# RWKV-7 time-mixing layer with a chunked state recurrence

A Trainium2 kernel in Tile, and a series of changes to it. Each change is traced through the code, then its result is given.

The kernel computes one RWKV-7 time-mixing layer in blocks of 256 tokens and chunks of 32. Its first part runs the projections as matmuls of split F32R operands and stores per-chunk matrices in `sm_d`, `bt_d` and `pl_d`. The recurrence reloads the first two into the rings `stat` (4 tiles) and `dk` (4), loads `vc_d` into the ring `xs` (3), and for each chunk `r_state`, `r_u`, `r_d` and `r_y` issue TensorE matmuls whose PSUM results ScalarE or VectorE moves out. Between these, `tail` normalises and gates each 128-token tile, transposes it through a single PSUM slot, and queues the output matmuls `mm` in `dense`. Inside `manual_schedule` the compute engines keep the order of the code, while Tile adds the semaphores and the waits for slots.

## The inputs

The reference program's inputs, by name, type and shape:

~~~text
x: float32 [1, 2048, 1024]
l0_norm: float32 [1024]
l0_mu: float32 [6, 1024]
l0_w_in: float32 [1024, 4224]
l0_w_up: float32 [64, 1024]
l0_w0: float32 [1024]
l0_a_up: float32 [64, 1024]
l0_a0: float32 [1024]
l0_k_k: float32 [1024]
l0_k_a: float32 [1024]
l0_r_k: float32 [16, 64]
l0_gn_w: float32 [1024]
l0_gn_b: float32 [1024]
l0_w_out: float32 [1024, 1024]
l1_norm: float32 [1024]
l1_w_in: float32 [1024, 6176]
l1_conv_w: float32 [4, 4096]
l1_conv_b: float32 [4096]
l1_dt_bias: float32 [32]
l1_a_log: float32 [32]
l1_d_skip: float32 [32]
l1_gnorm_w: float32 [2048]
l1_w_out: float32 [2048, 1024]
l2_norm: float32 [1024]
l2_w_in: float32 [1024, 4096]
l2_q_norm: float32 [64]
l2_k_norm: float32 [64]
l2_w_out: float32 [1024, 1024]
l3_norm: float32 [1024]
l3_mu: float32 [6, 1024]
l3_w_in: float32 [1024, 4256]
l3_w_up: float32 [64, 1024]
l3_w0: float32 [1024]
l3_a_up: float32 [64, 1024]
l3_a0: float32 [1024]
l3_k_k: float32 [1024]
l3_k_a: float32 [1024]
l3_r_k: float32 [16, 64]
l3_gn_w: float32 [1024]
l3_gn_b: float32 [1024]
l3_w_out: float32 [1024, 1024]
l3_v_up: float32 [32, 1024]
l3_v0: float32 [1024]
~~~

## The kernel

This version passes the check below. Parts that the changes do not touch are left out, as marked.

~~~python
import math
from collections import deque
from contextlib import ExitStack
import concourse.bass as bass
import concourse.tile as tile
from concourse import mybir
F32 = mybir.dt.float32
F32R = mybir.dt.float32r
I32 = mybir.dt.int32
BF16 = mybir.dt.bfloat16
AF = mybir.ActivationFunctionType
ALU = mybir.AluOpType
AX = mybir.AxisListType
PSUM = bass.MemoryType.PSUM
DRAM = bass.MemoryType.DRAM
P = 128
D = 1024
NCT = D // P
HEADS = 16
N = 64
NP = 8
L = 32
TB = 256
NC = TB // L
NORM_EPS = 1e-6
F, BG, EV, EV0, GWE, BNE, LOW, SLOW, FAST, INV, INVC = (2, 4), 1.6, (0, 0, 0), (0, 0, 0), 0, 0, 36, 0.7, 1.3, (8, 10), 0.5
LIM = 1.0
TURN = 1e-9
INL = (0, 0, 3, 3, 3, 0, 0, 0)
INA, INB = (0, 0, 0, 4, 3, 3, 3, 1), (0, 0, 4, 2, 2, 2, 0, 1)
PEE = mybir.EngineType.PE
MANUAL = {PEE, mybir.EngineType.DVE, mybir.EngineType.Activation, mybir.EngineType.Pool}
GN_EPS = 64e-5
PARAMS = ("norm", "mu_r", "mu_w", "mu_k", "mu_v", "mu_a", "mu_g", "w0", "a0", "k_k", "k_a", "r_k")
PI = {n: i for i, n in enumerate(PARAMS)}
def rwkv7_kernel(ctx, tc, a, T):
    nc = tc.nc
    NB = T // TB
    NT = T // P
    NCH = T // L
    mul, add, sub = ALU.mult, ALU.add, ALU.subtract
    def stt(out, in0, s, in1, op0, op1):
        return nc.vector.scalar_tensor_tensor(out=out, in0=in0, scalar=s, in1=in1, op0=op0, op1=op1)
    def tt(out, in0, in1, op):
        return nc.vector.tensor_tensor(out=out, in0=in0, in1=in1, op=op)
    def ts(out, in0, s1, s2, op0, op1=None):
        if op1 is None:
            nc.vector.tensor_scalar(out=out, in0=in0, scalar1=s1, scalar2=None, op0=op0)
        else:
            nc.vector.tensor_scalar(out=out, in0=in0, scalar1=s1, scalar2=s2, op0=op0, op1=op1)
    def act(out, in_, f, **k):
        nc.scalar.activation(out, in_, f, **k)
    cpool = ctx.enter_context(tc.tile_pool(name="cpool", bufs=1))
    dram = ctx.enter_context(tc.tile_pool(name="dram", bufs=1, space=DRAM))
    consts = cpool.tile([P, 192], F32, name="consts")
    nc.sync.dma_start(consts, a["consts"])
    ident = consts[:, 0:128]
    mask = consts[:, 128:192]
    prm = cpool.tile([P, len(PARAMS), NCT], F32, name="prm")
    nc.sync.dma_start(prm, a["params"])
    def pr(n, i):
        return prm[:, PI[n], i : i + 1]
    dprm = cpool.tile([P, 4, NCT], F32, name="dprm")
# ... lines 64 to 67 left out
    rstd = cpool.tile([P, NT], F32, name="rstd")
    v_d = dram.tile([T, D], F32, name="v_d")
    vc_d = dram.tile([T, D], F32, name="vc_d")
    g_d = dram.tile([T, D], F32, name="g_d")
    lo_d = [dram.tile([P, TB], F32, name=f"lo_d{b}") for b in range(NB)]
    up_d = dram.tile([NP, P, 2, P], F32, name="up_d")
    mkr_d = [dram.tile([P, 2, NCT, TB], F32, name=f"mkr_d{b}") for b in range(NB)]
    bn_d = [dram.tile([2, P, HEADS], F32, name=f"bn_d{b}") for b in range(NB)]
    wo_d = lambda p: mkr_d[2 + p // 4].rearrange("p k c t -> p (k c t)")[:, p % 4 * D : p % 4 * D + D]
    pl_d = [dram.tile([P, NC, NP], F32, name=f"pl_d{b}") for b in range(NB)]
    sm_d = [dram.tile([P, 2, NC, NP, 64], F32, name=f"sm_d{b}") for b in range(NB)]
    bt_d = [dram.tile([P, NC // 2, 2, NP, 64], F32, name=f"bt_d{b}") for b in range(NB)]
    def split(hi, lo, x, eng=None):
        nc.scalar.copy(hi, x)
        (eng or nc.vector).tensor_tensor(out=lo, in0=x, in1=hi.bitcast(F32), op=sub)
    def rsqrt(pool, out, x, shape, nm):
        y = pool.tile(shape, F32, name=nm + "y", tag="rq", bufs=3)
        t = pool.tile(shape, F32, name=nm + "t", tag="rq", bufs=3)
        h = pool.tile(shape, F32, name=nm + "h", tag="rq", bufs=3)
# ... lines 87 to 92 left out
    mixp = ctx.enter_context(tc.tile_pool(name="mixp", bufs=1))
    wpool = ctx.enter_context(tc.tile_pool(name="wpool", bufs=4 * NCT))
    def wtile(nm, shape, dt=F32R):
        return wpool.tile(shape, dt, name=nm, tag="w")
    def stager(pool, n, bufs, tag="stage"):
        def f(nm):
            return pool.tile([P, n], F32, name=nm, tag=tag, bufs=bufs)
        f.n, f.ahead = n, bufs
        return f
# ... lines 102 to 104 left out
        def load(i):
            st.append(stage(f"{nm}s{i}"))
            nc.sync.dma_start(st[i], src[i // k * P : (i // k + 1) * P, i % k * stage.n : (i % k + 1) * stage.n])
        def ahead(n):
            while len(st) < min(n, k * NCT):
                load(len(st))
        def step(i):
            ct, q = divmod(i, k)
            if q == 0:
                hi.append(wtile(f"{nm}h{ct}", [P, D]))
                lo.append(wtile(f"{nm}l{ct}", [P, D]))
            ahead(i + stage.ahead)
            sl = slice(q * stage.n, (q + 1) * stage.n)
            split(hi[ct][:, sl], lo[ct][:, sl], st[i], eng(i))
# ... lines 119 to 124 left out
        def ahead(n_):
            while len(st) < min(n_, NP * NCT // n):
                p, q = divmod(len(st), NCT // n)
                st.append(stage(f"{nm}s{len(st)}").rearrange("p (c n) -> p c n", n=P))
                nc.sync.dma_start(st[-1], src[n * P * q : n * P * (q + 1), p * P : (p + 1) * P].rearrange("(c p) n -> p c n", p=P))
        def step(i):
            p, q = divmod(i, NCT // n)
            if q == 0:
                hi.append(wtile(f"{nm}h{p}", [P, NCT, P]))
                lo.append(wtile(f"{nm}l{p}", [P, NCT, P]))
            ahead(i + stage.ahead)
            sl = slice(q * n, (q + 1) * n)
            split(hi[p][:, sl], lo[p][:, sl], st[i])
        ahead(stage.ahead)
        return ((lambda c, p: hi[p][:, c]), (lambda c, p: lo[p][:, c])), [lambda i=i: step(i) for i in range(NP * NCT // n)]
    def do(steps, lo=0, hi=1):
        for x in steps[int(lo * len(steps)) : int(hi * len(steps))]:
            x()
# ... lines 143 to 146 left out
        def step(x):
            raw = lo[:, x].bitcast(F32)
            nc.scalar.copy(hi[:, x], raw)
            (nc.gpsimd if pool and x % 2 else nc.vector).tensor_tensor(out=lo[:, x], in0=raw, in1=hi[:, x].bitcast(F32), op=sub)
        return [lambda x=x: step(x) for x in range(NCT)]
    def passes(lh, ll, rh, rl):
        for ct in range(NCT):
            for k, (x, y) in enumerate(((lh, rh), (lh, rl), (ll, rh))):
                yield x(ct), y(ct), ct == 0 and k == 0, ct == NCT - 1 and k == 2
    def gate(rows, ns, ps, pool, nm):
        go = pool.tile([P, 512], F32, name=f"go{nm}", tag="vo", bufs=3)
        act(go, ps, AF.Tanh, scale=0.5)
        stt(go, go, 1.0, ps, add, mul)
        nc.sync.dma_start(g_d[rows, ns], go)
    def urgent():
        return tc.high_priority(offset=100000)
    kv = lambda h: slice(64 * h, 64 * h + L)
    bu = lambda h: slice(64 * h + L, 64 * h + 2 * L)
    ca, cr = slice(0, L), slice(L, 2 * L)
    half = lambda h: slice(64 * h, 64 * h + 64)
    stat, dk, xs = [], [], []
    def load_c(ch):
        g, c = divmod(ch, NC)
        nc.sync.dma_start(stat[ch % len(stat)], sm_d[g][:, :, c])
        for h in range(2):
            nc.sync.dma_start(dk[ch % len(dk)][half(h), h], bt_d[g][half(c % 2), c // 2, h])
    def load_v(ch):
        x = xs[ch % len(xs)]
        for h in range(2):
            nc.gpsimd.memset(x[bu(h), h], 0.0)
            nc.sync.dma_start(x[kv(h), h],
                              vc_d[ch * L : (ch + 1) * L, 512 * h : 512 * h + 512].rearrange("t (p n) -> t p n", n=N))
    pls, bns, ys, misc, bank, evs, more = {}, {}, {}, [], [None] * 4, list(EV0), [None]
    first = [0]
    live = lambda w: misc[0][:, 256 * w : 256 * w + 256].rearrange("p (q n) -> p q n", q=4)
    def new_y(t):
        ys[t] = more[0](t)
    def load_g(g):
        o = 512 + 64 * (g % 2)
        pls[g] = misc[0][:, o : o + 64].rearrange("p (c e) -> p c e", e=NP)
        o = 640 + 32 * (g % 3)
        bns[g] = misc[0][:, o : o + 32].rearrange("p (c e) -> p c e", e=NP)
        for h in range(2):
            nc.sync.dma_start(pls[g][half(1 - h)], pl_d[g][half(h)])
            nc.sync.dma_start(bns[g][half(h)], bn_d[g].rearrange("q (c t) h -> t (q c) h", t=64)[:, :, NP * h : NP * h + NP])
    def ev(i, h):
        return nc.vector.tensor_copy if h < evs[i] else nc.scalar.copy
    def r_state(ch, w):
        st, x, y = stat[ch % len(stat)], xs[ch % len(xs)], bank[w][:, ch % 2]
        for p in range(4):
            for h in range(2):
                nc.tensor.matmul(y[half(h), p], st[:, h, 4 * w + p], x[:, h, 4 * w + p], start=(p == 0), stop=(p == 3),
                                 tile_position=(0, 64 * h))
        gs = live(w)
        with urgent():
            for h in range(2):
                nc.scalar.copy(gs[bu(h)], y[kv(h)])
    def r_u(ch, w):
        st, x, gs = stat[ch % len(stat)], xs[ch % len(xs)], live(w)
        for p in range(4):
            for h in range(2):
                rb = bu(h)
                nc.tensor.matmul(bank[2][rb, p], st[rb, h, 4 * w + p, ca], gs[rb, p], start=True, stop=True,
                                 tile_position=(rb.start, rb.start))
        with urgent():
            for h in range(2):
                ev(0, h)(x[bu(h), h, 4 * w : 4 * w + 4], bank[2][bu(h)])
    def r_d(ch, w):
        if ch + 1 == NCH:
            return
        d, x = dk[ch % len(dk)], xs[ch % len(xs)]
        dp = bank[3]
        for p in range(4):
            for h in range(2):
                nc.tensor.matmul(dp[half(1 - h), p], d[:, h, 4 * w + p], x[:, h, 4 * w + p], start=True, stop=True,
                                 tile_position=(0, 64 * (1 - h)))
        g, c = divmod(ch, NC)
        with urgent():
            for h in range(2):
                H = half(1 - h)
                tt(xs[(ch + 1) % len(xs)][H, h, 4 * w : 4 * w + 4], dp[H],
                   pls[g][H, c, 4 * w : 4 * w + 4, None].broadcast_to([64, 4, N]), mul)
    def r_y(ch, w):
        st, x, c = stat[ch % len(stat)], xs[ch % len(xs)], ch % 4
        for p in range(4):
            for h in range(2):
                rb = bu(h)
                nc.tensor.matmul(bank[w][rb, ch % 2, p], st[rb, h, 4 * w + p, cr], x[rb, h, 4 * w + p], start=False,
                                 stop=(p == 3), skip_group_check=True, tile_position=(rb.start, rb.start))
        t = ch // 4
        if c == 0 and w == 0:
            new_y(t)
        with urgent():
            for h in range(2):
                o = 64 * h + L * (c % 2)
                ev(2, h)(ys[t][o : o + L, c // 2, 4 * w : 4 * w + 4], bank[w][bu(h), ch % 2])
    def chunk(ch, state, fill):
        g, c = divmod(ch, NC)
        if c == 2 and g + 1 < NB:
            load_g(g + 1)
        r_state(ch, 0)
# ... lines 248 to 254 left out
            load_v(ch + 2)
        if ch + 3 < NCH:
            load_c(ch + 3)
        r_u(ch, 0)
        fill(1)
        r_state(ch, 1)
        state()
# ... lines 262 to 265 left out
        fill(3)
    dense, evacs, turned, served, al = deque(), deque(), set(), [0.0, 0.0], {}
    eng = lambda i: nc.gpsimd if i else nc.vector
    def fill(n):
        served[0] = min(served[0], 6) + n * (FAST if len(dense) > 2 * LOW else 1 if len(dense) > LOW else SLOW)
        while served[0] > 0 and dense:
            dense.popleft()[0]()
            served[0] -= 1
    def drain(key):
        while any(x[1] == key for x in dense):
            dense.popleft()[0]()
    def tail(t):
        y = ys.pop(t)
        b, q = t // 2, t % 2
        orow = slice(t * P, (t + 1) * P)
        bc = lambda z: z[:, :, None].broadcast_to([P, z.shape[1], N])
        bn = bns[b][:, 2 * q : 2 * q + 2]
        st, out = {}, []
        part = lambda c: (slice(None), c // 2, slice(4 * (c % 2), 4 * (c % 2) + 4))
        def step(us):
            return lambda fn: out.append((us, fn))
        def sml(nm):
            return al["sml"](f"{nm}{t}")
        def load_bonus(k):
            st["v", k] = v = al["v"](f"v{t}_{k}")
            r0 = t * P + 64 * k
            for h in range(2):
                nc.sync.dma_start(v[half(h)], v_d[r0 : r0 + 64, 512 * h : 512 * h + 512].rearrange("t (p n) -> t p n", n=N))
        def scale_bonus(k):
            nc.gpsimd.tensor_tensor(out=st["v", k], in0=st["v", k], in1=bc(bn[:, k]), op=mul)
        def square(c):
            st["sq", c] = al["sq"](f"sq{t}_{c}")
            act(st["sq", c], y[part(c)], AF.Square)
        @step(0.1)
        def _():
            st["var"], st["rst"] = sml("var"), sml("rst")
            load_bonus(0)
            load_bonus(1)
            square(0)
            square(1)
        for c in range(4):
            @step(0.4)
            def _(c=c):
                nc.vector.tensor_reduce(st["var"][part(c)], st["sq", c], AX.X, add)
                if c < 2:
                    square(c + 2)
# ... lines 312 to 314 left out
        def _():
            var = st["var"]
            st["rg"], st["rm"] = sml("g"), sml("m")
            ts(var, var, 1.0 / N, GN_EPS, mul, add)
            ts(st["rg"].bitcast(I32), var.bitcast(I32), -0.5, 1597463007.0, mul, add)
            rs_ts(var, var, -0.5, mul)
        for it in range(3):
            @step(al["newton"])
            def _(it=it):
                var, g, m = st["var"], st["rg"], st["rm"]
                rs_tt(m, g, g)
                rs_tt(m, m, var)
                rs_ts(m, m, 1.5, add)
                rs_tt(g if it < 2 else st["rst"], m, g)
        for k in range(2):
            out.append((0.1, lambda k=k: scale_bonus(k)))
        out.extend([(None, None), (0.6, lambda: None)] * al["wait"])
        def norm(c):
            x, i = y[part(c)], part(c)[2]
            tt(x, x, bc(st["rst"][part(c)]), mul)
            eng(GWE).tensor_tensor(out=x, in0=x, in1=al["gw"][:, i], op=mul)
        def bonus(c):
            x = y[part(c)]
            eng(BNE).tensor_tensor(out=x, in0=x, in1=st["v", c // 2][:, part(c)[2]], op=add)
        def gating(c):
            x, i = y[part(c)], part(c)[2]
            tt(x, x, al["gb"][:, i], add)
            tt(x, x, st["g", c // 2][:, i], mul)
        def transpose(k):
            if k == 0:
                drain(t - 2)
                st["oh"], st["ol"] = (al["o"](f"o{x}{t}") for x in "hl")
            else:
                turned.add(t)
            st["ps", k] = ps = al["yt"](f"yt{t}{k}")
            for j in range(4):
                nc.tensor.transpose(ps[:, j], y[:, k, 2 * j : 2 * j + 2].rearrange("p x n -> p (x n)"), ident)
        def load_gate(k):
            st["g", k] = g = al["gt"](f"gt{t}{k}")
            r0 = t * P + 64 * k
            for h in range(2):
                nc.sync.dma_start(g[half(h)], g_d[r0 : r0 + 64, 512 * h : 512 * h + 512].rearrange("t (p n) -> t p n", n=N))
        turn = lambda k: st["ps", k].rearrange("p j (h t) -> p h j t", h=2)
        four = lambda z, k: z[:, :, 64 * k : 64 * k + 64].rearrange("p (h j) t -> p h j t", h=2)
        def high(k):
            nc.scalar.copy(four(st["oh"], k), turn(k))
        def rest(k):
            tt(four(st["ol"], k), turn(k), four(st["oh"], k).bitcast(F32), sub)
        def load_x(n, q):
            o = n * 512 + q * 256
            st["x", n, q] = yp.tile([P, 256], F32, name=f"xr{t}{n}{q}", tag="xr", bufs=3)
            nc.sync.dma_start(st["x", n, q], a["x"][orow, o : o + 256])
        def mm(n, ct, k):
            ns = slice(n * 512, (n + 1) * 512)
            if ct == 0 and k == 0:
                while len(evacs) > 2:
                    evacs.popleft()[1]()
                st[n] = sps.tile([P, 512], F32, name=f"ops{t}{n}", tag="dense", bufs=3)
                load_x(n, 0)
                load_x(n, 1)
            ps, oh, ol = st[n], st["oh"], st["ol"]
            l, r = ((oh, wo[0]), (oh, wo[1]), (ol, wo[0]))[k]
            nc.tensor.matmul(ps, l[:, ct], r(ct, ns), start=(ct == 0 and k == 0), stop=(ct == NCT - 1 and k == 2))
            if ct == NCT - 1 and k == 2:
                evacs.append((0.4, lambda: store(n, 0)))
                evacs.append((0.4, lambda: store(n, 1)))
        def store(n, q):
            x, o = st["x", n, q], n * 512 + q * 256
            stt(x, st[n][:, q * 256 : q * 256 + 256], 0.5, x, mul, add)
            nc.sync.dma_start(a["out"][orow, o : o + 256], x)
        out.append((0.0, lambda: (load_gate(0), load_gate(1))))
        for c in range(4):
            out.append((0.7, lambda c=c: norm(c)))
            out.append((0.4, lambda c=c: bonus(c)))
            out.append((0.7, lambda c=c: gating(c)))
        cut = len(out)
        for k in range(2):
            out.extend([(None, None), (TURN, lambda k=k: transpose(k)), (None, None), (0, lambda k=k: high(k)), (0.7, lambda k=k: rest(k))])
        out.append((0.0, lambda: dense.extend((lambda n=n, ct=ct, k=k: mm(n, ct, k), t)
                                              for n in range(2) for ct in range(NCT) for k in range(3))))
        return out[:cut], out[cut:]
    def inversion(g, z, tmp):
        def load():
            for h in range(2):
                nc.sync.dma_start(z[half(h)], sm_d[g][bu(h), h, :, :, ca].rearrange("s c p t -> (c p) s t"))
        def step(j):
            n = L - 1 - j
            t3 = tmp()[:, 0 : j * n].rearrange("p (s t) -> p s t", t=n)
            tt(t3, z[:, 0:j, j : j + 1].broadcast_to([P, j, n]), z[:, j : j + 1, j + 1 :].broadcast_to([P, j, n]), mul)
            tt(z[:, 0:j, j + 1 :], z[:, 0:j, j + 1 :], t3, add)
            if j == 1:
                nc.vector.memset(z.rearrange("p s t -> p (s t)")[:, 0 : L * L : L + 1], 1.0)
                for h in range(2):
                    nc.sync.dma_start(sm_d[g][bu(h), h, :, :, ca].rearrange("s c p t -> (c p) s t"), z[half(h)])
        return [load] + [lambda j=j: step(j) for j in range(L - 2, 0, -1)]
    with ExitStack() as p0:
        mix = p0.enter_context(tc.tile_pool(name="mix", bufs=1))
        mixa, mixb = ([(mix if m == "a" else mixp).tile([P, NCT, TB], F32R, name=f"mix{m}{x}", tag=m + x) for x in "hl"]
                      for m in "ab")
        bcs = [None]
        def make_bc(b, nm):
            ps = ops.tile([P, TB], F32, name=f"bcp{nm}{b}", tag="bcp")
            for q in range(2):
                dg = hp.tile([P, P], F32, name=f"dg{nm}{b}{q}", tag="dg", bufs=1)
                ts(dg, ident, rstd[:, 2 * b + q : 2 * b + q + 1], None, mul)
                nc.tensor.matmul(ps[:, q * P : (q + 1) * P], ones, dg, start=True, stop=True)
            bc = hp.tile([P, TB + 1], F32, name=f"bc{nm}{b}", tag="bc")
# ... lines 422 to 428 left out
        def make_h(b, ct, bc, nm):
            x = hp.tile([P, TB + 1], F32, name=f"x{nm}{b}{ct}", tag="x")
# ... lines 431 to 435 left out
            h = hp.tile([P, TB + 1], F32, name=f"h{nm}{b}{ct}", tag="h")
            stt(h, x, pr("norm", ct), bc, mul, mul)
            dx = hp.tile([P, TB], F32, name=f"dx{nm}{b}{ct}", tag="dx")
            tt(dx, h[:, 0:TB], h[:, 1:], sub)
            return h, dx, x[:, 0:TB]
        def proj(ps, *k):
            for x, y, first, last in passes(*k):
                nc.tensor.matmul(ps, x, y, start=first, stop=last)
        with ExitStack() as pa:
            hp = pa.enter_context(tc.tile_pool(name="hp", bufs=2))
            ops = pa.enter_context(tc.tile_pool(name="ops", bufs=1, space=PSUM))
            sp = pa.enter_context(tc.tile_pool(name="sp", bufs=2))
            cp = pa.enter_context(tc.tile_pool(name="cp", bufs=1))
            pps = pa.enter_context(tc.tile_pool(name="pps", bufs=3, space=PSUM))
            ones = cp.tile([P, P], F32, name="ones")
            nc.gpsimd.memset(ones, 1.0)
            def stats(b):
                ms = cp.tile([P, 2, 2], F32, name=f"ms{b}", tag="ms")
# ... lines 454 to 459 left out
                ms2 = cp.tile([P, 2], F32, name=f"msb{b}", tag="ms2")
# ... lines 461 to 468 left out
            wls = [[cp.tile([P, NCT, P], F32R, name=nm + x) for x in "hl"] for nm in ("own", "bef")]
# ... lines 470 to 477 left out
            def split_up():
                for q in range(2):
                    ups = stage(f"ups{q}")
                    nc.sync.dma_start(ups, a["up"][:, 512 * q : 512 * q + 512])
                    parts = [sp.tile([P, 512], F32R, name=f"up{x}{q}", tag="vo", bufs=3) for x in "hl"]
# ... lines 483 to 488 left out
            for b in range(NB):
                (mvh, mvl), (mgh, mgl) = mixa, mixb
                lps = pps.tile([P, TB], F32, name=f"lps{b}", tag="lps", bufs=1)
                for ct in range(NCT):
                    h, dx, xt = make_h(b, ct, bc, "a")
                    hh = hp.tile([P, TB + 1], F32R, name=f"hh{b}{ct}", tag="hh")
                    hl = hp.tile([P, TB + 1], F32R, name=f"hl{b}{ct}", tag="hl", bufs=1)
# ... lines 496 to 504 left out
                    for i, nm in enumerate("kr"):
                        mo = hp.tile([P, TB], F32, name=f"mo{nm}{b}{ct}", tag="mo")
# ... lines 507 to 516 left out
                lo = sp.tile([P, TB], F32, name=f"lo{b}", tag="lo", bufs=1)
# ... lines 518 to 525 left out
                for n in range(2):
                    for q in range(2):
                        rows, ns = slice((2 * b + q) * P, (2 * b + q + 1) * P), slice(n * 512, (n + 1) * 512)
                        ps = pps.tile([P, 512], F32, name=f"vps{b}{q}{n}", tag="vg")
                        proj(ps, lambda c: mvh[:, c, q * P : (q + 1) * P], lambda c: mvl[:, c, q * P : (q + 1) * P],
                             lambda c: wv[0](c, ns), lambda c: wv[1](c, ns))
                        vo = sp.tile([P, 8, N], F32, name=f"vo{b}{q}{n}", tag="vo", bufs=3)
                        nc.scalar.copy(vo, ps.rearrange("p (h n) -> p h n", n=N))
                        nc.sync.dma_start(v_d[rows, ns].rearrange("t (h n) -> t h n", n=N), vo)
                        mn = sp.tile([P, 8], F32, name=f"mn{b}{q}{n}", tag="mn")
                        nc.vector.tensor_reduce(mn, vo, AX.X, add)
                        ts(mn, mn, 1.0 / N, None, mul)
                        vc = sp.tile([P, 8, N], F32, name=f"vc{b}{q}{n}", tag="vo", bufs=3)
# ... lines 539 to 546 left out
                for n in range(2):
                    for q in range(2):
                        rows, ns = slice((2 * b + q) * P, (2 * b + q + 1) * P), slice(n * 512, (n + 1) * 512)
                        ps = pps.tile([P, 512], F32, name=f"gps{b}{q}{n}", tag="vg")
# ... lines 551 to 553 left out
        with ExitStack() as pb:
            def pool(n, bufs, **k):
                return pb.enter_context(tc.tile_pool(name=n, bufs=bufs, reuse_waits="tile", **k))
            tp, kp, sm = pool("tp", 5), pool("kp", 9), pool("sm", 1)
            kps, aps_ = pool("kps", 2, space=PSUM), pool("aps", 1, space=PSUM)
            selb = sm.tile([80, NP * P], BF16, name="selb")
            for q in range(2):
                qs = slice(q * 512, (q + 1) * 512)
                s = kp.tile([P, 512], F32, name=f"sels{q}", tag="mt", bufs=2)
                nc.scalar.dma_start(s[0:80], a["sel"][:, qs])
                nc.scalar.copy(selb[:, qs], s[0:80])
            rmask = sm.tile([P, NC, L], BF16, name="rmask")
            nc.gpsimd.memset(rmask, 1.0)
            nc.gpsimd.memset(rmask[:, :, 0:1], 0.0)
            rsT = sm.tile([80, TB], BF16, name="rsT")
            nc.gpsimd.memset(rsT, 0.0)
            C = -0.5 * math.exp(-0.5)
            hsel = sm.tile([P, 2, 32], F32, name="hsel")
            nc.sync.dma_start(hsel.rearrange("p i c -> p (i c)"), a["hsel"])
            cb = sm.tile([P, 1], F32, name="cb")
# ... lines 574 to 577 left out
            def product(nm, b, p, **k):
                return pairs[nm](p)[:, :, p % 2] if b == NB - 1 else kp.tile([P, NC, 64], F32, name=f"{nm}{b}{p}", **k)
            def store(dst, x, nm, b, p, rows):
                if b == NB - 1 and p % 2:
                    nc.sync.dma_start(dst[:, :, p - 1 : p + 1].rearrange("r c e n -> r c (e n)"),
                                      pairs[nm](p)[rows].rearrange("r c e n -> r c (e n)"))
                elif b < NB - 1:
                    nc.sync.dma_start(dst[:, :, p], x[rows])
            def k_proj(b, p):
                if p == 0:
                    st["ss", b] = aps_.tile([P, 2, TB], F32, name=f"ssp{b}", tag="ssp")
                sl = slice(p * P, (p + 1) * P)
                mh, ml = mixb if b else mixa
                ps = kps.tile([P, 2, TB], F32, name=f"kps{b}{p}", tag="kr")[:, 0]
                proj(ps, lambda c: wk[0](c, sl), lambda c: wk[1](c, sl), lambda c: mh[:, c], lambda c: ml[:, c])
                yield
                k = kp.tile([P, TB], F32, name=f"k{b}{p}", tag="k")
                nc.scalar.copy(k, ps)
                sq = tp.tile([P, TB], F32, name=f"sq{b}{p}", tag="sq", bufs=2)
                act(sq, ps, AF.Square, scale=pr("k_k", p))
                ks[b, p], sqs[b, p] = k, sq
            def sums(dst, src, b, p0):
                for p in range(p0, p0 + 2):
                    i, j = divmod(p, 4)
                    nc.tensor.matmul(dst[32 * j : 32 * j + 32, 0], hsel[:, i], src.pop((b, p)), start=(i == 0), stop=(i == 1),
                                     tile_position=(0, 32 * j))
            def save(bank, b, nm):
                c = tp.tile([P, TB], F32, name=f"{nm}c{b}", tag="t")
                with urgent():
                    nc.scalar.copy(c, bank[:, 0])
                return c
            def tokenmajor(c, bank):
                for q in range(2):
                    nc.tensor.transpose(bank[:, 1, q * P : (q + 1) * P], c[:, q * P : (q + 1) * P], ident)
                return bank[:, 1].rearrange("p (q j x) -> p q j x", q=2, j=4)[:, :, :, 0:4]
            def rs_a(b):
                tr = tokenmajor(st["ssc"], st["ss", b])
                ss = sm.tile([P, 2, 16], F32, name=f"ss{b}", tag="ss", bufs=2)
                with urgent():
                    ts(ss.rearrange("p q (j x) -> p q j x", x=4), tr, 2.0, 2e-24, mul, ALU.max)
                    rs = sm.tile([P, 2, 16], F32, name=f"rsk{b}", tag="ss", bufs=2)
                    rsqrt(sm, rs, ss, [P, 2, 16], f"rk{b}")
                st["rs", b] = rs
            def rs_b(b):
                rs = st.pop(("rs", b))
                tr = st.pop(("ss", b))[:, 0]
                for q in range(2):
                    nc.tensor.transpose(tr[0:16, q * P : (q + 1) * P], rs[:, q], ident)
                r1 = tp.tile([P, TB], F32, name=f"r1{b}", tag="t")[0:16]
                r2 = tp.tile([P, TB], F32, name=f"r2{b}", tag="t").bitcast(BF16)[0:16, 0:TB]
                with urgent():
                    nc.scalar.copy(rsT[0:16], tr[0:16])
                    tt(r1, tr[0:16], rsT[0:16], sub)
                    nc.scalar.copy(r2, r1)
                    nc.scalar.copy(rsT[32:48], r2)
                    tt(rsT[64:80], r1, r2, sub)
            def bn_new(b):
                st["bn", b] = aps_.tile([P, 2, TB], F32, name=f"bnp{b}", tag="bnp")
            def bn_save(b):
                sums(st["bn", b], us, b, 6)
                st["bnc"] = save(st["bn", b], b, "bn")
            def bn_out(b):
                tr = tokenmajor(st["bnc"], st.pop(("bn", b)))
                bn = sm.tile([P, 2, HEADS], F32, name=f"bn{b}", tag="ss", bufs=2)
                for h in range(2):
                    nc.vector.tensor_copy(bn[:, :, 8 * h : 8 * h + 8].rearrange("p q (i j) -> p q i j", j=4),
                                          tr.rearrange("p q j (i h) -> p q h i j", h=2)[:, :, h])
                nc.sync.dma_start(bn_d[b].rearrange("q p h -> p q h"), bn)
            def load_lo(b):
                raw = tp.tile([P, TB], F32, name=f"lor{b}", tag="t")
                nc.sync.dma_start(raw, lo_d[b])
                return raw
            def split_lo(b, raw):
                x = sm.tile([P, 3, TB], F32R, name=f"lo{b}", tag="lo")
# ... lines 652 to 657 left out
                st["pl", b] = sm.tile([P, NC, NP], F32, name=f"plast{b}", tag="plast", bufs=2)
            def load_up(p):
                up = sm.tile([P, 2, P], F32R, name=f"up{p}", tag="up", bufs=2)
                st.setdefault("up", deque()).append(up)
                nc.sync.dma_start(up.bitcast(F32), up_d[p % NP])
            def chain_a(b, p):
# ... lines 664 to 666 left out
                def t_(nm):
                    return tp.tile([P, TB], F32, name=f"{nm}{b}{p}", tag="t")
                up = st["up"].popleft()
                st["wa"] = aps_.tile([P, 2, TB], F32, name=f"wa{b}{p}", tag="wa0")
                wup = [st["wa"][:, 0], aps_.tile([P, TB], F32, name=f"wa1_{b}{p}", tag="wa1")]
# ... lines 672 to 683 left out
                u = tp.tile([P, TB], F32, name=f"u{b}{p}", tag="u", bufs=3)
# ... lines 685 to 688 left out
                e = tp.tile([P, NC, L + 1], F32, name=f"e{b}{p}", tag="e", bufs=2)
# ... lines 690 to 696 left out
            def chain_b(b, p):
                sl = slice(p * P, (p + 1) * P)
                rb = st.pop("wa")[:, 1] if b == NB - 1 else aps_.tile([P, 2, TB], F32, name=f"rb{b}{p}", tag="yb")[:, 0]
# ... lines 700 to 706 left out
                bk = kp.tile([P, NC, 64], F32, name=f"bk{b}{p}", tag="rk", bufs=4)
# ... lines 708 to 721 left out
            def chain_c():
                b, p, ra, bk, e, u, ps = *st.pop("c"), st.pop("rps")
                tt(ra[:, :, cr], c3(ps), e[:, :, 1:], mul)
                stt(u, ps, pr("r_k", p), u, mul, mul)
                for h in range(2):
                    store(sm_d[b][half(1 - h), h], ra, "ra", b, p, half(h))
                st["m"] = b, p, ra, bk
            def r_psum(b, p):
                return kps.tile([P, 2, TB], F32, name=f"rps{b}{p}", tag="kr")[:, 0]
            def prod_t():
                if "t" not in st:
                    return
                b, p, bk = st.pop("t")
                ps = aps_.tile([P, NC // 2, P], F32, name=f"tps{b}{p}", tag="mt")
                for i in range(NC // 2):
                    nc.tensor.transpose(ps[:, i], bk[:, 2 * i : 2 * i + 2].rearrange("p q n -> p (q n)"), ident)
                bo = product("bo", b, p, tag="mt", bufs=2)
                with urgent():
                    nc.scalar.copy(bo, ps.rearrange("p i (h n) -> p (i h) n", h=2))
                store(bt_d[b].rearrange("r i h e n -> r (i h) e n"), bo, "bo", b, p, slice(None))
            def prod_m():
                if "m" not in st:
                    return
                b, p, ra, bk = st.pop("m")
                ps = aps_.tile([P, NC, 64], F32, name=f"mps{b}{p}", tag="mt")
                for c in range(NC):
                    for h in range(2):
                        H = half(h)
                        nc.tensor.matmul(ps[H, c], bk[H, c], ra[H, c], start=True, stop=True, tile_position=(64 * h, 64 * h))
                st["t"] = b, p, bk
                mo = product("mo", b, p, tag="mt", bufs=2)
                with urgent():
                    tt(mo, ps, mask[:, None].broadcast_to([P, NC, 64]), mul)
                for h in range(2):
                    store(sm_d[b][half(h), h], mo, "mo", b, p, half(h))
            def preload():
                misc.append(wtile("misc", [P, D], F32))
                aux = wtile("aux", [P, D], F32)
                al["gw"] = aux[:, 0:512].rearrange("p (h n) -> p h n", n=N)
                al["gb"] = aux[:, 512:1024].rearrange("p (h n) -> p h n", n=N)
                al["aux"] = iter(misc[0][:, x : x + 16].rearrange("p (k h) -> p k h", k=2) for x in range(736, 1024, 16))
                nc.sync.dma_start(aux, a["gn_wb"])
                stat.extend(wtile(f"stat{i}", [P, 2, NP, 64], F32) for i in range(4))
                dk.extend(wtile(f"dk{i}", [P, 2, NP, 64], F32) for i in range(4))
                xs.extend(wtile(f"x{i}", [P, 2, NP, N], F32) for i in range(3))
                y0 = [wtile(f"y0{t}", [P, 2, NP, N], F32) for t in range(3)]
                more[0] = lambda t: y0[t]
                for h in range(2):
                    H = half(1 - h)
                    nc.gpsimd.memset(xs[0][H, h], 0.0)
                    for x in dk:
                        nc.gpsimd.tensor_copy(x[H, h], ident[H, None, H].broadcast_to([64, NP, N]))
                load_v(0)
                load_c(0)
            inv = deque()
            def take(q, n):
                for _ in range(min(n, len(q))):
                    q.popleft()()
            def step(b, p):
# ... lines 781 to 784 left out
                if p == 6:
                    raw = load_lo(b + 1)
                if b > 2 and p in (1, 3):
                    x = 2 * (b - 3) + (p == 3)
                    nc.scalar.dma_start(wo_d(x), a["w_out"][x * P : (x + 1) * P])
                if final and b + 2 == NB:
                    preload()
                def k_next():
                    for n in st["kn"]:
                        kn.append(k_proj(b + 1, n))
                        next(kn[-1])
                        break
                if "c" in st:
                    chain_c()
                if p == 2 and b > 0:
                    bn_out(b - 1)
                if first:
# ... lines 802 to 804 left out
                if p == 1 and b > 0:
                    z = sm.tile([P, L, L], F32, name=f"z{b}", tag="z")
                    inv.extend(inversion(b - 1, z, lambda: tp.tile([P, TB], F32, name=f"tm{b}", tag="t")))
# ... lines 808 to 894 left out
            with tc.manual_schedule(engines=MANUAL):
# ... lines 896 to 904 left out
                two = [mix.tile([P, 2, NC, 2, 64], F32, name=f"two{x}", tag="a" + x) for x in "hl"]
# ... lines 906 to 909 left out
                ud = kps.tile([P, 2, 4, N], F32, name="ud", tag="kr")
                bank[2], bank[3] = ud[:, 0], ud[:, 1]
                bank[0] = aps_.tile([P, 2, 4, N], F32, name="yb0", tag="yb")
                def last():
                    ga = st["ga"]
                    chain_c()
                    prod_t()
                    nc.sync.dma_start(pl_d[b - 1], st["pl", b - 1])
                    rs_b(b)
                    load_c(2)
                    take(mixes, NCT)
                    for _ in range(3):
                        next(ga, None)
                    for p in range(NP):
                        take(inv, INL[p])
                        gb, rs = chain_b(b, p), r_proj(b, p, rp)
                        if p == 1:
                            bn_save(b - 1)
                        prod_m()
                        if p == 0:
                            bank[1] = aps_.tile([P, 2, 4, N], F32, name="yb1", tag="ssp")
                        if p == 2:
                            bn_out(b - 1)
                            bn_new(b)
# ... lines 934 to 936 left out
                        next(rs)
                        next(gb)
                        next(ga, None)
                        wo_step(p - 1, 1)
                        yield
                        next(rs)
                        next(ga, None)
# ... lines 944 to 950 left out
                        if p + 1 < NP:
                            ga = chain_a(b, p + 1)
                            next(ga)
                        if p % 2 == 0 and p:
                            sums(st["bn", b], us, b, p - 2)
                        wo_step(p - 1, 3)
                        yield
                    nc.sync.dma_start(pl_d[b], st["pl", b])
                    prod_m()
                    wo_step(NP - 1, 0)
# ... lines 961 to 968 left out
                def wo_load(p):
                    for i in range(2):
                        wo_t[i].append(wtile(f"wo{'hl'[i]}{p}", [P, D]))
                    nc.sync.dma_start(wo_t[1][p].bitcast(F32), wo_d(p))
                def wo_step(p, i):
                    if p >= 0 and i == 0:
                        wo_load(p)
                    if p > 0 and i == 1:
                        wo_split(p - 1, 1)
                    if p >= 0 and i == 3:
                        wo_split(p, 0)
                def wo_split(p, q):
                    hi, lo = (wo_t[x][p][:, 512 * q : 512 * q + 512] for x in range(2))
                    split(hi, lo, lo.bitcast(F32))
                zv = sm.tile([P, 2, NP, N], F32, name="zv", tag="z")
                vs = iter((zv[:, 0], zv[:, 1]))
                al["sml"] = lambda nm: next(al["aux"])
                al["sq"] = lambda nm: tp.tile([P, 4, N], F32, name=nm, tag="sq", bufs=2)
                al["v"] = lambda nm: next(vs)
                al.update(rs=nc.vector, newton=0.8, wait=0)
                al["o"] = lambda nm: mixp.tile([P, 2, NCT, P], F32R, name=nm, tag="b" + nm[1])[:, 0]
                al["yt"] = lambda nm: aps_.tile([P, 4, P], F32, name=nm, tag="wa0")
                al["gt"] = lambda nm: kp.tile([P, NP, N], F32, name=nm, tag="mt", bufs=2)
                early = deque()
                def fill_last(i):
                    next(steps)
                    us = 0
                    while early:
                        if early[0][0] is None:
                            early.popleft()
                            if us:
                                break
                        elif us + early[0][0] > LIM or early[0][0] is TURN and i != 2:
                            break
                        else:
                            us += early[0][0]
                            early.popleft()[1]()
                steps = last()
                for p in range(NP + 1):
                    chunk(p, lambda: None, fill_last)
                    if p == NP // 2:
                        for x in tail(0):
                            early.extend(x)
                r_d(NP, 1)
                r_y(NP, 1)
                while early:
                    fn = early.popleft()[1]
                    if fn:
                        fn()
    with ExitStack() as p1:
        def pool(n, bufs, **k):
            return p1.enter_context(tc.tile_pool(name=n, bufs=bufs, reuse_waits="tile", **k))
        c1, yp = pool("c1", 1), pool("yp", 1)
        sps, tps = pool("sps", 1, space=PSUM), pool("tps", 1, space=PSUM)
        for w in range(2):
            bank[w] = sps.tile([P, 2, 4, N], F32, name=f"ybank{w}")
        bank[2] = sps.tile([P, 4, N], F32, name="ubank")
        bank[3] = sps.tile([P, 4, N], F32, name="dp")
        work = deque()
        evs[:] = EV
        al.update(rs=nc.gpsimd, newton=0, wait=2)
        al["sml"] = lambda nm: yp.tile([P, 2, NP], F32, name=nm, tag="sml", bufs=8)
        al["sq"] = lambda nm: yp.tile([P, 4, N], F32, name=nm, tag="big", bufs=4)
        al["v"] = lambda nm: yp.tile([P, NP, N], F32, name=nm, tag="v", bufs=4)
        al["o"] = lambda nm: yp.tile([P, NCT, P], F32R, name=nm, tag=nm[:2], bufs=2)
        al["yt"] = lambda nm: tps.tile([P, 4, P], F32, name=nm, tag="tps")
        al["gt"] = lambda nm: yp.tile([P, NP, N], F32, name=nm, tag="gt", bufs=2)
        def background(us):
            served[1] = min(served[1] + us, us)
            fresh = True
            while evacs or work:
                u, fn = (evacs or work)[0]
                if not fresh and (u is None or u > served[1]):
                    break
                (evacs or work).popleft()
                if u is None:
                    continue
                fresh = False
                fn()
                served[1] -= u
        def more_y(t):
            while t > 5 and t - 3 not in turned:
                background(1)
            return yp.tile([P, 2, NP, N], F32, name=f"y{t}", tag="y", bufs=3)
        more[0], first[0] = more_y, NC + 1
        with tc.manual_schedule(engines=MANUAL):
            work.extend((0.7, lambda q=q: wo_split(NP - 1, q)) for q in range(2))
            for x in tail(1):
                work.extend(x)
            z = c1.tile([P, L, L], F32, name="z_")
            tm = c1.tile([P, 4 * N], F32, name="tm_")
            inv = deque()
            for g in (NB - 2, NB - 1):
                load, *cols = inversion(g, z, lambda: tm)
                inv.extend([(0, load)] + [(None, None), (0, lambda: None)] * 4)
                inv.extend((INVC, x) for x in cols)
            inv_g = inv[L + 6][1]
            inv_last = inv[-1][1]
            def after(i):
                if i % 2:
                    background(BG)
                fill(F[i % 2])
# ... lines 1071 to 1089 left out
def layout(inputs, np):
    f = lambda k: np.asarray(inputs[k], dtype=np.float32) if inputs[k].dtype != np.float32 else np.asarray(inputs[k])
    x = f("x")[0]
    T = x.shape[0]
# ... lines 1094 to 1124 left out
def kernel(**inputs):
# ... lines 1126 to 1129 left out
    T = arrays["x"].shape[0]
    nc = bacc.Bacc("TRN2", target_bir_lowering=False, num_devices=1)
    a = {n: nc.dram_tensor(n, v.shape, mybir.dt.from_np(v.dtype), kind="ExternalInput").ap() for n, v in arrays.items()}
    a["out"] = nc.dram_tensor("out", (T, D), F32, kind="ExternalOutput").ap()
# ... lines 1134 to 1138 left out
~~~

## The check

Each version is built for the chip and then run in the instruction-level simulator with its race detector on. The run must end, and the outputs must be finite and agree with the reference within bounds. A version can fail by a data race (a PSUM bank conflict among them), a semaphore race, a deadlock, NaN or inf, wrong values, a read of memory that it has not written, or a refusal by the build. The simulator fills memory that was never written with NaN and refuses most reads of bytes that still belong to an earlier tile. Tile gives a tile its slot at its first write; tiles of one tag take their slots in the order in which the code first writes them, while other ready work may be reordered; a deadlock over slots is found when the kernel is built.

## Change 1, to the kernel above

This one passes the check and is taken as given; some later changes start from it.

~~~diff
--- before.py
+++ after.py
@@ -25,7 +25,6 @@
 NORM_EPS = 1e-6
 F, BG, EV, EV0, GWE, BNE, LOW, SLOW, FAST, INV, INVC = (2, 4), 1.6, (0, 0, 0), (0, 0, 0), 0, 0, 36, 0.7, 1.3, (8, 10), 0.5
 LIM = 1.0
-TURN = 1e-9
 INL = (0, 0, 3, 3, 3, 0, 0, 0)
 INA, INB = (0, 0, 0, 4, 3, 3, 3, 1), (0, 0, 4, 2, 2, 2, 0, 1)
 PEE = mybir.EngineType.PE
@@ -189,6 +188,12 @@
         for h in range(2):
             nc.sync.dma_start(pls[g][half(1 - h)], pl_d[g][half(h)])
             nc.sync.dma_start(bns[g][half(h)], bn_d[g].rearrange("q (c t) h -> t (q c) h", t=64)[:, :, NP * h : NP * h + NP])
+    def decay(ch):
+        g, c = divmod(ch, NC)
+        for h in range(2):
+            H = half(1 - h)
+            nc.gpsimd.tensor_tensor(out=dk[ch % len(dk)][H, h], in0=ident[H, None, H].broadcast_to([64, NP, N]),
+                                    in1=pls[g][H, c, :, None].broadcast_to([64, NP, N]), op=mul)
     def ev(i, h):
         return nc.vector.tensor_copy if h < evs[i] else nc.scalar.copy
     def r_state(ch, w):
@@ -220,12 +225,9 @@
             for h in range(2):
                 nc.tensor.matmul(dp[half(1 - h), p], d[:, h, 4 * w + p], x[:, h, 4 * w + p], start=True, stop=True,
                                  tile_position=(0, 64 * (1 - h)))
-        g, c = divmod(ch, NC)
         with urgent():
             for h in range(2):
-                H = half(1 - h)
-                tt(xs[(ch + 1) % len(xs)][H, h, 4 * w : 4 * w + 4], dp[H],
-                   pls[g][H, c, 4 * w : 4 * w + 4, None].broadcast_to([64, 4, N]), mul)
+                ev(1, h)(xs[(ch + 1) % len(xs)][half(1 - h), h, 4 * w : 4 * w + 4], dp[half(1 - h)])
     def r_y(ch, w):
         st, x, c = stat[ch % len(stat)], xs[ch % len(xs)], ch % 4
         for p in range(4):
@@ -255,6 +257,7 @@
             load_v(ch + 2)
         if ch + 3 < NCH:
             load_c(ch + 3)
+            decay(ch + 3)
         r_u(ch, 0)
         fill(1)
         r_state(ch, 1)
@@ -389,7 +392,10 @@
             out.append((0.7, lambda c=c: gating(c)))
         cut = len(out)
         for k in range(2):
-            out.extend([(None, None), (TURN, lambda k=k: transpose(k)), (None, None), (0, lambda k=k: high(k)), (0.7, lambda k=k: rest(k))])
+            out.extend([(None, None), (0, lambda k=k: transpose(k)), (None, None), (0, lambda k=k: high(k))])
+            if k == 1:
+                out.append((0.7, lambda: rest(0)))
+        out.append((0.7, lambda: rest(1)))
         out.append((0.0, lambda: dense.extend((lambda n=n, ct=ct, k=k: mm(n, ct, k), t)
                                               for n in range(2) for ct in range(NCT) for k in range(3))))
         return out[:cut], out[cut:]
@@ -748,6 +754,7 @@
                     for h in range(2):
                         H = half(h)
                         nc.tensor.matmul(ps[H, c], bk[H, c], ra[H, c], start=True, stop=True, tile_position=(64 * h, 64 * h))
+                nc.gpsimd.tensor_tensor(out=bk, in0=bk, in1=st["pl", b][:, :, p : p + 1].broadcast_to([P, NC, 64]), op=mul)
                 st["t"] = b, p, bk
                 mo = product("mo", b, p, tag="mt", bufs=2)
                 with urgent():
@@ -767,10 +774,7 @@
                 y0 = [wtile(f"y0{t}", [P, 2, NP, N], F32) for t in range(3)]
                 more[0] = lambda t: y0[t]
                 for h in range(2):
-                    H = half(1 - h)
-                    nc.gpsimd.memset(xs[0][H, h], 0.0)
-                    for x in dk:
-                        nc.gpsimd.tensor_copy(x[H, h], ident[H, None, H].broadcast_to([64, NP, N]))
+                    nc.gpsimd.memset(xs[0][half(1 - h), h], 0.0)
                 load_v(0)
                 load_c(0)
             inv = deque()
@@ -918,6 +922,7 @@
                     rs_b(b)
                     load_c(2)
                     take(mixes, NCT)
+                    decay(0)
                     for _ in range(3):
                         next(ga, None)
                     for p in range(NP):
@@ -927,6 +932,7 @@
                             bn_save(b - 1)
                         prod_m()
                         if p == 0:
+                            decay(1)
                             bank[1] = aps_.tile([P, 2, 4, N], F32, name="yb1", tag="ssp")
                         if p == 2:
                             bn_out(b - 1)
@@ -937,6 +943,8 @@
                         next(rs)
                         next(gb)
                         next(ga, None)
+                        if p == 0:
+                            decay(2)
                         wo_step(p - 1, 1)
                         yield
                         next(rs)
@@ -988,7 +996,7 @@
                 al.update(rs=nc.vector, newton=0.8, wait=0)
                 al["o"] = lambda nm: mixp.tile([P, 2, NCT, P], F32R, name=nm, tag="b" + nm[1])[:, 0]
                 al["yt"] = lambda nm: aps_.tile([P, 4, P], F32, name=nm, tag="wa0")
-                al["gt"] = lambda nm: kp.tile([P, NP, N], F32, name=nm, tag="mt", bufs=2)
+                al["gt"] = lambda nm: kp.tile([P, NP, N], F32, name=nm, tag="rk", bufs=4)
                 early = deque()
                 def fill_last(i):
                     next(steps)
@@ -998,7 +1006,7 @@
                             early.popleft()
                             if us:
                                 break
-                        elif us + early[0][0] > LIM or early[0][0] is TURN and i != 2:
+                        elif us + early[0][0] > LIM:
                             break
                         else:
                             us += early[0][0]
~~~

## Change 2, on top of change 1

~~~diff
--- before.py
+++ after.py
@@ -943,8 +943,6 @@
                         next(rs)
                         next(gb)
                         next(ga, None)
-                        if p == 0:
-                            decay(2)
                         wo_step(p - 1, 1)
                         yield
                         next(rs)
@@ -996,7 +994,7 @@
                 al.update(rs=nc.vector, newton=0.8, wait=0)
                 al["o"] = lambda nm: mixp.tile([P, 2, NCT, P], F32R, name=nm, tag="b" + nm[1])[:, 0]
                 al["yt"] = lambda nm: aps_.tile([P, 4, P], F32, name=nm, tag="wa0")
-                al["gt"] = lambda nm: kp.tile([P, NP, N], F32, name=nm, tag="rk", bufs=4)
+                al["gt"] = lambda nm: kp.tile([P, NCT, 64], F32, name=nm, tag="rk", bufs=4)
                 early = deque()
                 def fill_last(i):
                     next(steps)
@@ -1040,7 +1038,7 @@
         al["v"] = lambda nm: yp.tile([P, NP, N], F32, name=nm, tag="v", bufs=4)
         al["o"] = lambda nm: yp.tile([P, NCT, P], F32R, name=nm, tag=nm[:2], bufs=2)
         al["yt"] = lambda nm: tps.tile([P, 4, P], F32, name=nm, tag="tps")
-        al["gt"] = lambda nm: yp.tile([P, NP, N], F32, name=nm, tag="gt", bufs=2)
+        al["gt"] = lambda nm: yp.tile([P, NCT, 64], F32, name=nm, tag="gt", bufs=2)
         def background(us):
             served[1] = min(served[1] + us, us)
             fresh = True
~~~

The call `decay(2)` in `last` is removed, and the two `gt` tiles have their shape written as `[P, NCT, 64]` in place of `[P, NP, N]`. Two things are to be checked: whether the `half(1 - h)` rows of `dk[2]` are written before `r_d` of chunk 2 reads them, and whether the `gt` tiles keep the extents that `load_gate` and `gating` index.

In the version it starts from, `preload` writes `dk` only through `load_c(0)`, and `load_c` fills only `dk[ch % len(dk)][half(h), h]`. The `half(1 - h)` rows come from `decay` alone. With the call removed, `last` issues `decay(0)` and `decay(1)`, and `chunk(0)` issues `decay(3)`. The ring has 4 tiles, so the next call that reaches index 2 is `decay(6)`, issued in `chunk(3)`.

`r_d` of chunk 2 passes `d[:, h, 4 * w + p]` as the stationary operand, which is all 128 partitions. For each `h`, 64 of them were never written as `dk`. The tile is a `wtile` of tag `w`, a tag that held weight parts before, so those rows still carry an earlier tile's bytes. The read is refused, and on a chip stale weights would multiply the state.

The `gt` tiles are `[P, NCT, 64]` with `NCT = D // P` = 8 and `N` = 64. `NP` is also 8, so `[half(h)]` and `[:, i]` index the same extents. That place is sound, and the unwritten diagonal of `dk[2]` decides.

Verdict: it reads memory that it has not written, or goes out of bounds.

Result: the version read memory that it had not written, or went out of bounds.

~~~text
RuntimeError: Attempt to read data for sbuf tensor dk2_12920 (id: 1804) accessed memory that's potentially conflicting with
  - wkl4_4467 (line 95, 
~~~

## Change 3, to the kernel above

~~~diff
--- before.py
+++ after.py
@@ -998,7 +998,7 @@
                             early.popleft()
                             if us:
                                 break
-                        elif us + early[0][0] > LIM or early[0][0] is TURN and i != 2:
+                        elif us + early[0][0] > LIM:
                             break
                         else:
                             us += early[0][0]
@@ -1032,7 +1032,7 @@
         al["v"] = lambda nm: yp.tile([P, NP, N], F32, name=nm, tag="v", bufs=4)
         al["o"] = lambda nm: yp.tile([P, NCT, P], F32R, name=nm, tag=nm[:2], bufs=2)
         al["yt"] = lambda nm: tps.tile([P, 4, P], F32, name=nm, tag="tps")
-        al["gt"] = lambda nm: yp.tile([P, NP, N], F32, name=nm, tag="gt", bufs=2)
+        al["gt"] = lambda nm: yp.tile([P, NCT, 64], F32, name=nm, tag="gt", bufs=2)
         def background(us):
             served[1] = min(served[1] + us, us)
             fresh = True
~~~

The condition that held `TURN` steps back to `i == 2` in `fill_last` is dropped, and the second `gt` tile is declared `[P, NCT, 64]` instead of `[P, NP, N]`. Two things are to be checked: whether each early `transpose` meets a `wa0` slot whose previous tile has no accesses still to be issued, and whether the `gt` shape matches what `load_gate` and `gating` index.

`tail(0)` enters `early` after `chunk(4)`, so chunks 5 to 8 remain, with `i` from 0 to 3: 16 `fill_last` calls. With `LIM` at 1.0 the opening entries pack as 0.1 + 0.4 + 0.4, 0.4 + 0.4, 0.4, 0.8, 0.8 and 0.8 + 0.1 + 0.1, six calls. The twelve `norm`, `bonus` and `gating` entries cost 0.7, 0.4 and 0.7. Any two neighbours sum to 1.1 or more, so each takes its own call. Six and twelve make 18, so no `transpose` heads the queue within 16 calls.

Both are issued by the closing `while early:` loop, which never tested `TURN`. By then `last` is past its loop over `p`, because `wo_split(NP - 1, q)` uses the tile that `wo_step(NP - 1, 0)` loads after it. The uses of the last `wa` tile are issued, and `rest(0)` precedes `transpose(1)`, so the one `wa0` slot is free each time.

`NCT = D // P` is 8, as is `NP`, and `N` is 64. The `gt` tile keeps 2048 bytes per partition and every index of `load_gate` and `gating`.

Verdict: it passes the check.

Result: the version passed the check.

## Change 4, on top of change 1

~~~diff
--- before.py
+++ after.py
@@ -774,7 +774,10 @@
                 y0 = [wtile(f"y0{t}", [P, 2, NP, N], F32) for t in range(3)]
                 more[0] = lambda t: y0[t]
                 for h in range(2):
-                    nc.gpsimd.memset(xs[0][half(1 - h), h], 0.0)
+                    H = half(1 - h)
+                    nc.gpsimd.memset(xs[0][H, h], 0.0)
+                    for x in dk:
+                        nc.gpsimd.tensor_copy(x[H, h], ident[H, None, H].broadcast_to([64, NP, N]))
                 load_v(0)
                 load_c(0)
             inv = deque()
@@ -922,7 +925,6 @@
                     rs_b(b)
                     load_c(2)
                     take(mixes, NCT)
-                    decay(0)
                     for _ in range(3):
                         next(ga, None)
                     for p in range(NP):
@@ -932,7 +934,6 @@
                             bn_save(b - 1)
                         prod_m()
                         if p == 0:
-                            decay(1)
                             bank[1] = aps_.tile([P, 2, 4, N], F32, name="yb1", tag="ssp")
                         if p == 2:
                             bn_out(b - 1)
~~~

The `dk` diagonals are again filled with the identity in `preload`, and the calls `decay(0)` and `decay(1)` in `last` are removed. Two things are to be checked: whether chunks 0 and 1 get the correct state from `r_d` with an identity diagonal in `dk[0]` and `dk[1]`, and whether the later `decay` calls overwrite the identity in each `dk` tile before its chunk's `r_d` reads it.

In the version it starts from, `r_d` no longer multiplies by `pls`: it copies `dp` with `ev(1, h)`. The decay of the old state comes only from the `half(1 - h)` rows of `dk`, and that of the new input from `bk`, which `prod_m` multiplies by `st["pl", b]`. With `decay(0)` and `decay(1)` gone, `dk[0]` and `dk[1]` hold the identity that `preload` copies.

For chunk 0 this is harmless, because `xs[0]` has its state rows set to 0.0 and a factor on zero changes nothing. For chunk 1 the state in `xs[1]` is what chunk 0 wrote. The identity passes it undecayed, while the added `bk` part is decayed. Chunk 2 starts from S plus input where w·S plus input is due, and that error is carried through every later `r_d`.

The other tiles are in order. `decay(2)` in `last` overwrites `dk[2]`, `decay(3)` in `chunk(0)` overwrites `dk[3]`, and `chunk(1)` and `chunk(2)` overwrite `dk[0]` and `dk[1]` for chunks 4 and 5. Chunk 1's missing factor alone gives wrong outputs from chunk 2 on.

Verdict: it gives wrong values.

Result: the version gave wrong values.

~~~text
output 0 (1, 2048, 1024): relative error 2.631e-02 (under 2e-2 is asked for); farthest at (0, 64, 474): 1.030806064605713 for -1.0074894428253174
~~~
